# A change to a kernel

A Trainium2 kernel in Tile. Each change is traced through the code before it is run; then its result is given, and at the end why.

## The inputs

From the reference program:

~~~python
D_MODEL = 1024
BATCH = 1
SEQ = 512
DEPTH = 2
N_META = 16
Q_BLOCK = 128
GROUP_HEAD_DIM = 64
D_MIX = D_MODEL
ATTN_HEADS = 8
ATTN_HEAD_DIM = 64
D_ATTN = ATTN_HEADS * ATTN_HEAD_DIM
D_CONV = D_MIX // 4
D_SC = D_MIX - D_ATTN - D_CONV
CONV_KERNEL = 31
SC_KERNEL = 3
D_FF = 2816
FFN_KERNEL = 3
RMS_EPS = 1e-6
LN_EPS = 1e-5
IN_SPLITS = (D_ATTN, D_ATTN, D_ATTN, ATTN_HEADS,
             D_CONV, D_CONV,
             D_SC, D_SC, D_SC)
D_IN = sum(IN_SPLITS)
NEG_INF = -1e30
kernel_name = "hymba_style_fox_conformer_shortconv_hybrid"
_drawn_inputs = setup_inputs
def setup_inputs(seed: int = 0) -> dict:
    key = jax.random.key(seed)
    ks = jax.random.split(key, 20)
    f32 = jnp.float32
    def nrm(k, shape, scale):
        return jax.random.normal(k, shape, f32) * scale
    def gain(k, shape):
        return 1.0 + 0.05 * jax.random.normal(k, shape, f32)
    x = jax.random.normal(ks[0], (BATCH, SEQ, D_MODEL), f32)
    meta_tokens = nrm(ks[1], (N_META, D_MODEL), 1.0)
    col_scale = np.ones((D_IN,), np.float32)
    f0 = 3 * D_ATTN
    col_scale[f0:f0 + ATTN_HEADS] = 0.1
    w_in = nrm(ks[2], (DEPTH, D_MODEL, D_IN), D_MODEL ** -0.5) * jnp.asarray(col_scale)
    b_forget = jax.random.uniform(ks[3], (DEPTH, ATTN_HEADS), f32, 3.0, 6.0)
    return {
        "x": x,
        "meta_tokens": meta_tokens,
        "mix_pre_g": gain(ks[4], (DEPTH, D_MODEL)),
        "mix_post_g": gain(ks[5], (DEPTH, D_MODEL)),
        "w_in": w_in,
        "b_forget": b_forget,
        "a_dw_w": nrm(ks[6], (DEPTH, CONV_KERNEL, D_CONV), CONV_KERNEL ** -0.5),
        "a_dw_b": nrm(ks[7], (DEPTH, D_CONV), 0.02),
        "a_ln_g": gain(ks[8], (DEPTH, D_CONV)),
        "a_ln_b": nrm(ks[9], (DEPTH, D_CONV), 0.02),
        "a_pw_w": nrm(ks[10], (DEPTH, D_CONV, D_CONV), D_CONV ** -0.5),
        "sc_conv_w": nrm(ks[11], (DEPTH, SC_KERNEL, D_SC), SC_KERNEL ** -0.5),
        "head_g": gain(ks[12], (DEPTH, D_MIX)),
        "w_out": nrm(ks[13], (DEPTH, D_MIX, D_MODEL), D_MIX ** -0.5),
        "ffn_pre_g": gain(ks[14], (DEPTH, D_MODEL)),
        "ffn_post_g": gain(ks[15], (DEPTH, D_MODEL)),
        "ffn_w_up": nrm(ks[16], (DEPTH, D_MODEL, 2 * D_FF), D_MODEL ** -0.5),
        "ffn_conv_w": nrm(ks[17], (DEPTH, FFN_KERNEL, 2 * D_FF), FFN_KERNEL ** -0.5),
        "ffn_w_down": nrm(ks[18], (DEPTH, D_FF, D_MODEL), D_FF ** -0.5),
    }
def setup_inputs(seed=0):
    import zlib
    import numpy as np
    out = dict(_drawn_inputs(seed))
    spreads = {}
    factors = {'a_ln_b': 4.381}
    for name, (base, spread) in spreads.items():
        noise = np.random.default_rng([zlib.crc32(name.encode()), seed]).standard_normal(out[name].shape)
        drawn = base * np.exp(spread * noise) if base else spread * noise
        out[name] = __import__('jax').numpy.asarray(drawn.astype(out[name].dtype))
    for name, factor in factors.items():
        out[name] = (out[name] * factor).astype(out[name].dtype)
    return out
~~~

## The kernel

This version passes the check below. Parts that the changes do not touch are left out, as marked.

~~~python
from collections import deque
from contextlib import ExitStack
import concourse.bass as bass
import concourse.tile as tile
from concourse import mybir
from concourse._compat import with_exitstack
from concourse.masks import make_identity, make_upper_triangular
F32 = mybir.dt.float32
F32R = mybir.dt.float32r
BF16 = mybir.dt.bfloat16
AF = mybir.ActivationFunctionType
ALU = mybir.AluOpType
P = 128
D = 1024
KD = D // P
L = 528
N_META = 16
H = L // 2
# ... lines 19 to 21 left out
CK = 31
# ... lines 23 to 86 left out
def chunk_cols(c):
    return sum(n for _, n in c[4])
def wide_ids(chunks):
    out = set(range(1, FIRST["ffn_w_down"]))
    for i, c in enumerate(chunks):
        if c[0] == "w_out" or (c[0] == "ffn_w_down" and c[2] + c[3] == NF):
# ... lines 93 to 95 left out
            if m == KD - 1:
                out.update(range(i + 2, i + 1 + FIRST[c[0]]))
# ... lines 98 to 103 left out
    def __init__(self, time=None):
        self.time = time
# ... lines 106 to 115 left out
        if self.open or any(u.time is None for u in self.users):
            return None
        return max((u.time for u in self.users), default=0.0)
class Ring:
    def __init__(self, bufs, taken=()):
        bufs = range(bufs) if isinstance(bufs, int) else bufs
        self.slots = deque(Slot() for _ in range(len(bufs) - len(taken)))
# ... lines 123 to 127 left out
        slot.buf = self.slots.popleft().buf
        self.slots.append(slot)
class When:
    def __init__(self, get):
        self.get = get
    @property
    def time(self):
        toks = self.get()
        return None if toks is None else Flow.ready(toks)
# ... lines 137 to 148 left out
class Flow:
# ... lines 150 to 159 left out
    def op(self, eng, us, fn, after=(), prio=1, lat=0.0, takes=()):
        tok = Tok()
        self.n += 1
        waits = list(after) + [Head(r) for r, _ in takes]
        self.pend.setdefault(eng, []).append((prio, self.n, us, fn, waits, tok, lat, self.now, takes))
        self.free.setdefault(eng, 0.0)
        return tok
    def mm(self, us):
        self.pe += us
        return Tok(self.pe + 0.17)
    def thread(self, gen, first=False):
        self.threads.insert(0 if first else len(self.threads), [gen, [Tok(self.pe)]])
    def grab(self, ring, slot=None):
# ... lines 173 to 189 left out
        return all(t[0] in self.lasting for t in self.threads) and all(o[0] >= 2 for ops in self.pend.values() for o in ops)
    def run(self, stop=None):
        while True:
# ... lines 193 to 195 left out
            for eng, ops in self.pend.items():
                can = [(r + self.HOP, o) for o in ops if (r := self.ready(o[4], o[7])) is not None]
                if can:
                    start = max(self.free[eng], min(r for r, _ in can))
                    o = min((o[0], r, o[1], o) for r, o in can if r <= start)[3]
                    if o[0] >= self.yields:
                        soon = [(r, q[0], q[1], q) for r, q in can if q[0] < o[0] - 0.5 and r < start + 0.6 * o[2]]
                        if soon:
                            start, _, _, o = min(soon)
# ... lines 205 to 207 left out
            if can:
                start = max(self.pe, min(r for r, _ in can))
# ... lines 210 to 216 left out
            if eng is not None:
                self.pend[eng].remove(o)
                _, _, us, fn, _, tok, lat, _, takes = o
# ... lines 220 to 222 left out
                self.free[eng] = start + us
                tok.time = start + us + lat
# ... lines 225 to 245 left out
def tile_hybrid_trunk(ctx: ExitStack, tc: tile.TileContext, xT, wflat, pv_d, out):
# ... lines 247 to 249 left out
    def T(pool, shape, dt, tag, bufs=None):
        uid[0] += 1
        kw = {} if bufs is None else {"bufs": bufs}
        return pool.tile(list(shape), dt, tag=tag, name=f"{tag}_{uid[0]}", **kw)
    const = ctx.enter_context(tc.tile_pool(name="const", bufs=1))
    keep = ctx.enter_context(tc.tile_pool(name="keep", bufs=1))
    wp = ctx.enter_context(tc.tile_pool(name="wp", bufs=3))
# ... lines 257 to 305 left out
    flow = Flow()
# ... lines 307 to 309 left out
    def half_sl(hf):
        return slice(H * hf, H * (hf + 1))
    def load_h(pool, src, prio=0):
        t = T(pool, [P, KD, L], F32, "h", 1)
        at = {(hf, k0): flow.op("sp", dma_us(2 * H), lambda k0=k0, hf=hf: nc.sync.dma_start(
            t[:, k0:k0 + 2, half_sl(hf)], src[:, k0:k0 + 2, half_sl(hf)]), prio=prio + 3 * hf, lat=dma_lat(2 * H))
# ... lines 316 to 337 left out
        return T(wx[0], [P, WCHUNK], F32R, tag) if i in wide else T(wp, [P, CHUNK], F32R, tag)
    def prep_one():
# ... lines 340 to 345 left out
        raw = T(wp, [P, CHUNK], F32, "raw", 3)
        nc.sync.dma_start(raw[:, :sz], wflat[offs[i]:offs[i] + P * sz].rearrange("(p s) -> p s", p=P))
        hi, lo = wtile(i, "whi"), wtile(i, "wlo")
        nc.scalar.copy(hi[:, :sz], raw[:, :sz])
# ... lines 350 to 358 left out
    def split_ahead():
# ... lines 360 to 363 left out
        raw = T(wp, [P, CHUNK], F32, "raw", 3)[:, :z - a]
        nc.sync.dma_start(raw, wflat[offs[i]:offs[i] + P * sz].rearrange("(p s) -> p s", p=P)[:, a:z])
        hi, lo = (T(wx[0], [P, WCHUNK], F32R, tag)[:, :z - a] for tag in ("whi", "wlo"))
        nc.scalar.copy(hi, raw)
# ... lines 368 to 370 left out
    def prefetch(n):
        while wpos[0] < len(chunks):
            if wpos[0] not in wide and sum(i not in wide for i, _ in ready) >= n:
# ... lines 374 to 381 left out
    def act(us, fn, *after, **kw):
        return flow.op("act", us, fn, after, **kw)
    def dve(us, fn, *after, **kw):
        return flow.op("dve", us, fn, after, **kw)
    def gp(us, fn, *after, **kw):
        return flow.op("pool", us, fn, after, **kw)
    def dma(out, in_, *after, **kw):
        return flow.op("sp", 0.35, lambda: nc.sync.dma_start(out, in_), after, **kw)
    class Early:
# ... lines 391 to 394 left out
        def begin(self, hf, i, *after):
# ... lines 396 to 398 left out
            flow.thread(self.steps(hf, i, after))
            flow.lasting.append(flow.threads[-1][0])
        def steps(self, hf, i, after):
            a, z = self.spans[hf]
            halves = (hf,) if a >= H * hf and z <= H * (hf + 1) else (0, 1)
            there = {k: When(lambda k=k: [t for h in halves for t in self.y_at[k, h]]
# ... lines 405 to 426 left out
    split = {"rot": Ring(3), "wide": Ring(WIDE), "pw": [Ring(1) for _ in range(DEPTH)]}
# ... lines 428 to 430 left out
        flow.now = flow.pe = max([flow.now, flow.pe] + list(flow.free.values()))
# ... lines 432 to 447 left out
    def plan_block(i, prio):
# ... lines 449 to 452 left out
        slot = Slot()
# ... lines 454 to 463 left out
        def high():
            box["hi"] = wtile(i, "whi")
            nc.scalar.copy(box["hi"][:, :sz], box["raw"][:, :sz])
        def low():
            lo = wtile(i, "wlo")
            nc.vector.tensor_sub(lo[:, :sz], box["raw"][:, :sz], box["hi"][:, :sz].bitcast(F32))
# ... lines 470 to 481 left out
        got = flow.op(queue, dma_us(sz), load, behind if queue == "wdma" else (), prio=prio, lat=dma_lat(sz), takes=[(raws, slot)])
        if queue == "sp":
            behind[:] = [got]
        a = act(act_us(sz), high, got, *fetched, prio=prio, takes=[(ring, b.slot)])
        filled[:] = [a]
        b.tok = dve(dve_us(sz), low, a, prio=prio)
        slot.close(b.tok)
        coming.append((i, b))
    def blocks_w(n):
        return [coming.popleft()[1] for _ in range(n)]
# ... lines 492 to 509 left out
    class First:
# ... lines 511 to 514 left out
        def alone(self, hf, both, *ids):
            slots = [(yield from flow.grab(pring[0]["mm" if both else "s"], self.slot[hf, ids[0]]))]
            t = mmt(slots[0].buf) if both else psum[:, slots[0].buf]
            for j, i in enumerate(ids):
                self.ps[hf, i] = t[:, j, :self.n[hf]] if both else t[:, :self.n[hf]]
                yield [self.ws[i].tok]
                for k in range(KD):
                    yield [When(lambda: self.at.get((hf, k)))]
# ... lines 523 to 525 left out
        def steps(self, hf, *group):
# ... lines 527 to 538 left out
            for k in range(KD):
                yield [When(lambda: self.at.get((hf, k - k % 2)))]
# ... lines 541 to 548 left out
    class Norms:
# ... lines 550 to 559 left out
        def square(self, key, k, src, n, *after, prio=1):
            apart = self.alone.get(key, self.apart.get(key[0], 0))
            s = self.sums.setdefault(key, {"parts": {}})
            us = act_us(2 * n)
# ... lines 564 to 567 left out
            if k == 0:
                a = act(us, lambda: squares(lambda: T(self.pool, [P, 2, H], F32, "acc", 2)[:, :, :n]), *after,
                        prio=prio, takes=[(self.acc, slot)])
                s["acc"], s["at"] = box, a
            else:
                a = act(us, lambda: squares(lambda: self.c_tile(n)), *after, prio=prio, takes=[(self.c, slot)])
                if k < KD - 2 * apart:
                    s["at"] = dve(dve_us(2 * n), lambda: nc.vector.tensor_add(s["acc"]["c"], s["acc"]["c"], box["c"]),
                                  a, s["at"], prio=prio)
# ... lines 577 to 584 left out
            box, slot = {"tiles": (0,)}, Slot()
# ... lines 586 to 591 left out
        def factor(self, key, n, out=None):
# ... lines 593 to 597 left out
            for j in range(n_parts):
                yield [When(lambda: there(j))]
# ... lines 600 to 604 left out
                tiles = box.get("tiles", (0, 1))
# ... lines 606 to 611 left out
            us, vs = act_us(n), dve_us(n)
# ... lines 613 to 616 left out
            a = act(us, ln, tok, prio=-1, takes=[(self.rs, mine)])
            b = act(us, lambda: nc.scalar.activation(s["t"], s["t"], AF.Exp, scale=-0.5), a, prio=-1)
            c = act(us, lambda: nc.scalar.activation(s["r"], s["t"], AF.Square), b, prio=-1)
# ... lines 620 to 632 left out
    def pre_norm(norms, key, hg, hg_at, a, z, at, hf, prio):
# ... lines 634 to 636 left out
        def pair(k, prio):
# ... lines 638 to 641 left out
            c = act(act_us(2 * n), lambda: nc.scalar.copy(hi, y), f, prio=prio)
# ... lines 643 to 646 left out
    def post_norm(norms, key, nkey, h, h_at, a, z, yp, g, g_next, at, hf, prio, out_at, y_out, on_pe=()):
# ... lines 648 to 651 left out
        for k in on_pe:
            if k:
                slots = []
                for _ in range(2):
# ... lines 656 to 693 left out
        for k in on_pe:
# ... lines 695 to 698 left out
            out_at[hf, k] = act(act_us(2 * n), lambda k=k, t=t: nc.scalar.copy(h[:, k:k + 2, a:z], t),
# ... lines 700 to 704 left out
    class Front:
        def __init__(self, pool, first):
            self.pool, self.first, self.at = pool, first, {}
            self.conv, self.apads, self.sigs = [], [], []
            for j in range(2):
                self.sigs.append(T(pool, [P, L], F32, ("sccx", "cxp")[j]))
                apad = T(pool, [P, L + CK - 1], F32, "apad", 2)
                nc.gpsimd.memset(apad[:, :CK - 1], 0.0)
                self.apads.append(apad)
                self.conv.append(T(pool, [P, L], F32, "cacc", 2))
        def gated(self, hf, j, tok, rz=None, rz_at=None):
            first, us = self.first, act_us(H)
            sig = self.sigs[j][:, half_sl(hf)]
            gate, got = first.ps[hf, 2 * j], first.ps[hf, 2 * j + 1]
# ... lines 719 to 722 left out
            b = act(us, lambda: nc.scalar.activation(sig, src, AF.Exp, scale=-1.0), b)
            a = b if rz is None else a
            b = act(us, lambda: nc.scalar.activation(sig, sig, AF.Ln, bias=c_one), b)
            b = act(us, lambda: nc.scalar.activation(sig, sig, AF.Exp, scale=-1.0), b)
            if rz is not None:
                b = dve(dve_us(H), lambda: nc.vector.tensor_mul(sig, sig, rz), b, prio=0)
            self.at[hf, j] = d = dve(dve_us(H), lambda: nc.vector.tensor_mul(
                self.apads[j][:, CK - 1 + H * hf:CK - 1 + H * (hf + 1)], got, sig), b, prio=0)
            for i in range(2):
                first.slot[hf, 2 * j + i].close(a, d)
    def mixer(l, ypool, first, close_first, spans, front, rz0_at):
# ... lines 734 to 739 left out
        if not begun_front:
            front = Front(ms.enter_context(tc.tile_pool(name=f"mq{l}", bufs=1, reuse_waits="tile")), first)
        mq = front.pool
        mp = ms.enter_context(tc.tile_pool(name=f"mp{l}", bufs=1, reuse_waits="tile"))
# ... lines 744 to 746 left out
        conv, apads, gated_at, gated = front.conv, front.apads, front.at, front.gated
        def tap(j, i):
            src = apads[j][:, i:i + L]
            if i == 0:
                nc.vector.tensor_scalar(conv[j], in0=src, scalar1=col("a_dw_w", CK * j),
                                        scalar2=col("a_dw_b", j), op0=ALU.mult, op1=ALU.add)
            else:
                nc.vector.scalar_tensor_tensor(conv[j], in0=src, in1=conv[j], scalar=col("a_dw_w", CK * j + i),
                                               op0=ALU.mult, op1=ALU.add)
        taps = []
        def conv_taps():
            last = [gated_at[1, j] for j in range(2)]
            for i in range(CK):
                for j in range(2):
                    last[j] = dve(stt_us(L), lambda j=j, i=i: tap(j, i), last[j], prio=4 if i < CK - LATE else 0.5)
            taps.extend(last)
        def renorm(k):
            c = half_sl(0)
# ... lines 765 to 773 left out
            a = act(act_us(2 * H), lambda: nc.scalar.copy(hi, box["t"]), d, prio=1)
# ... lines 775 to 792 left out
        flow.thread(firsts())
        flow.run(lambda: not flow.threads)
        sc, sc_at = {}, {}
        def sc_c(j):
            t = sc[j] = T(mq, [P, L], F32, "sccx")
            def use(hf, ps, tok, rz=None):
                c = half_sl(hf)
# ... lines 800 to 802 left out
                    return [e]
                sc_at[j, "c", hf] = act(act_us(H), lambda: nc.scalar.copy(t[:, c], ps), tok)
                return [sc_at[j, "c", hf]]
            return use
        def sc_x(j):
            t = sc[j]
            cx = T(mq, [P, L + 2], F32, "cxp")
            nc.gpsimd.memset(cx[:, :2], 0.0)
            got = []
            def shift(i):
                if i == 2:
                    nc.vector.tensor_scalar(t, in0=cx[:, 2:], scalar1=col("sc_w", 3 * j + 2), scalar2=None, op0=ALU.mult)
                else:
                    nc.vector.scalar_tensor_tensor(t, in0=cx[:, i:i + L], scalar=col("sc_w", 3 * j + i), in1=t,
                                                   op0=ALU.mult, op1=ALU.add)
            def use(hf, ps, tok, rz=None):
                c = half_sl(hf)
                got.append(dve(dve_us(H), lambda: nc.vector.tensor_mul(cx[:, 2 + H * hf:2 + H * (hf + 1)], ps, t[:, c]),
                               tok, sc_at[j, "c", hf], prio=0))
                if hf:
                    d = got
                    for i in (2, 0, 1):
                        d = [dve(stt_us(L), lambda i=i: shift(i), *d, prio=3)]
                    sc_at[j, "x"] = d[0]
                return [got[-1]]
            return use
        def sc_b(j):
            t = sc[j]
            def use(hf, ps, tok):
                c = half_sl(hf)
                d = dve(dve_us(H), lambda: nc.vector.tensor_mul(t[:, c], ps, t[:, c]), tok, sc_at[j, "x"], prio=0)
                sc_at[j, "b", hf] = d
                if hf:
                    flow.thread(sc_norm(j), True)
                return [d]
            return use
        evacs = []
        for i, make in ((4, sc_c), (5, sc_x)):
            use = make(0)
            for hf in range(2):
                evacs += use(hf, first.ps[hf, i], first.tok[hf, 5], rz0 if hf == 0 else None)
        flow.run(lambda: all(t.time is not None for t in evacs + renormed + list(gated_at.values())))
        close_first()
        ap = ms.enter_context(tc.tile_pool(name=f"ap{l}", bufs=1, side="right", reuse_waits="tile"))
        banks = {"mm": Ring((0, 1)), "s1": Ring((3, 4)), "st": Ring((5, 6)), "acc": Ring((2, 7))}
        rings = {"p": Ring(NPT), "rs": Ring(2)}
        def bank(kind):
            slot = yield from flow.grab(banks[kind])
            return psum[:, slot.buf], slot
        def proj(use):
            blk = yield from flow_w()
            w = blk.w
            for hf in range(2):
                d, slot = yield from bank("mm")
                d = d[:, :H]
                for k in range(KD):
                    mm3({hf: d}, w, [k], u_rhs, start=k == 0, stop=k == KD - 1)
                    tok = flow.mm(3 * mm_us(H))
                    if k < KD - 1:
                        yield
                if hf:
                    blk.slot.close(tok)
                slot.close(*use(hf, d, tok))
                yield
        def ytiles(i):
            return (T(ypool, [P, L], F32R, f"yhi{i}"), T(ypool, [P, L], F32R, f"ylo{i}"))
        def rsq(x, slot, eps, tok, prio=1):
            mine = Slot()
            box = {}
            us = act_us(H)
            def ln():
                box["r"], box["t"] = (T(mp, [P, H], F32, f"rs_{i}", 2) for i in "rt")
                nc.scalar.activation(box["r"], x, AF.Ln, bias=c_eps[eps] if eps else 0.0)
            a = act(us, ln, tok, prio=prio, takes=[(rings["rs"], mine)])
            b = act(us, lambda: nc.scalar.activation(box["r"], box["r"], AF.Exp, scale=-0.5), a, prio=prio)
            c = act(us, lambda: nc.scalar.activation(box["t"], box["r"], AF.Square), b, prio=prio)
            d = dve(dve_us(H), lambda: nc.vector.scalar_tensor_tensor(
                box["t"], in0=x, scalar=eps, in1=box["t"], op0=ALU.add, op1=ALU.mult), c, prio=prio)
            slot.close(a, d)
            e = dve(dve_us(H), lambda: nc.vector.scalar_tensor_tensor(
                box["t"], in0=box["t"], scalar=3.0, in1=box["r"], op0=ALU.subtract, op1=ALU.mult), d, prio=prio)
            return box, mine, e
        def head_norm(i, yt, hf, x, slot, eps, tok):
            if hf == 0:
                y[i] = ytiles(i)
            yhi, ylo = y[i]
            c = half_sl(hf)
            box, mine, e = rsq(x, slot, eps, tok)
            f = dve(stt_us(H), lambda: nc.vector.scalar_tensor_tensor(
                yt[:, c], in0=yt[:, c], scalar=gcol("head_g", i), in1=box["t"], op0=ALU.mult, op1=ALU.mult), e)
            mine.close(f)
            g = act(act_us(H), lambda: nc.scalar.copy(yhi[:, c], yt[:, c]), f)
            d = dve(dve_us(H), lambda: nc.vector.tensor_sub(ylo[:, c], yt[:, c], yhi[:, c].bitcast(F32)), g)
            y_at[i, hf] = [g, d]
            return d
        def plain_head_norm(i, yt, sq, toks, waits=()):
            sqs = [act(act_us(H), lambda hf=hf: nc.scalar.activation(sq[:, half_sl(hf)], yt[:, half_sl(hf)], AF.Square),
                       toks[hf], *waits) for hf in range(2)]
            out = []
            for hf in range(2):
                yield [sqs[hf]]
                ps, slot = yield from bank("mm")
                nc.tensor.matmul(ps[:, :H], lhsT=bd, rhs=sq[:, half_sl(hf)], start=True, stop=True)
                out.append(head_norm(i, yt, hf, ps[:, :H], slot, RMS_EPS, flow.mm(4 * mm_us(H))))
                yield
            return out
        def sc_norm(j):
            sq = T(mq, [P, L + 2], F32, "cxp")[:, :L]
            yield from plain_head_norm(6 + j, sc[j], sq, [sc_at[j, "b", hf] for hf in range(2)])
            sc_done[j] = True
        sc_done = {}
        fx = T(ap, [P, 5, HEADS], F32, "fx")
        nc.gpsimd.memset(fx, 0.0)
        vals = T(ap, [P, 5, HEADS, DH], F32, "vals")
        nc.gpsimd.memset(vals[:, 4], 0.0)
        pw_place[0] = lambda: T(ap, [P, 1024], F32R, "pw")
        gt = T(ap, [P, 5, HEADS], F32, "gt")
        causal = T(ap, [P, 400], BF16, "causal")
        nc.gpsimd.memset(causal, 0.0)
        nc.gpsimd.affine_select(out=causal[:, 400 - P:], in_=causal[:, 400 - P:], compare_op=ALU.is_ge, fill=NEG, base=0,
                                pattern=[[-1, P]], channel_multiplier=1)
        kh = [[T(ap, [P, L], F32R, f"k{i}{p}") for p in range(2)] for i in range(4)]
        qh = [[T(ap, [P, L], F32R, f"q{i}{p}") for p in range(2)] for i in range(4)]
        def rows(hd):
            main = DH * (hd % 2)
            aux = DH - main
            return slice(main, main + DH), slice(aux, aux + DH), slice(aux + 32, aux + 33)
        for i in range(4):
            _, other, mrow = rows(i)
            aux = other.start
            mset(kh[i][0][other], 0.0)
            mset(kh[i][0][mrow], 1.0)
            mset(qh[i][0][aux:aux + 32], 1.0)
            mset(qh[i][0][aux + 32:aux + 64], 0.0)
        g_hl = [T(mp, [P, L], F32, "sq", 2)[:HEADS].bitcast(F32R) for _ in range(2)]
        pts = [T(ap, [P, P0[5]], F32, f"p{i}") for i in range(NPT)]
        for t in pts:
            nc.gpsimd.memset(t[:, P0[4]:], 0.0)
        v_at = {}
        def v_proj(j):
            blks = []
            for _ in range(2):
                blks.append((yield from flow_w()))
            wv = [b.w for b in blks]
            nw = wv[0][0].shape[-1]
            fs, vs = [], []
            def out(b, n, ps, tok):
                src = ps[:n, :256].rearrange("p (h d) -> p h d", d=DH)
                c = _COLS["b_forget"]
                a = act(act_us(256), lambda: nc.scalar.copy(vals[:n, b, 4 * j:4 * j + 4], src), tok)
                vs.append(a)
                if nw == 256:
                    return [a]
                fs.append(dve(0.2, lambda: nc.vector.tensor_add(fx[:n, b, :], ps[:n, 256:nw], pv[:n, c:c + HEADS]),
                              tok, prio=0))
                return [a, fs[-1]]
            for b in range(5):
                n = min(P, L - P * b)
                ps, slot = yield from bank("mm")
                for k in range(KD):
                    w = wv[k // 4]
                    for p, (wi, ui) in enumerate(((0, 0), (0, 1), (1, 0))):
                        nc.tensor.matmul(ps[:n, :nw],
                                         lhsT=(uhi, ulo)[ui][:, k, P * b:P * b + n],
                                         rhs=w[wi][:, k % 4, :],
                                         start=k == 0 and p == 0, stop=k == KD - 1 and p == 2)
                    tok = flow.mm(3 * mm_us(nw))
# ... lines 970 to 977 left out
            if nw > 256:
                flow.thread(forget_gate(fs), True)
        def forget_gate(toks):
# ... lines 981 to 1000 left out
            for b0, b1 in ((0, 3), (3, 5)):
# ... lines 1002 to 1008 left out
                a = act(act_us(w), lambda ps=ps, c=c, w=w: nc.scalar.copy(g_hl[0][:, c], ps[:HEADS, :w]),
# ... lines 1010 to 1026 left out
        def q_proj(j):
            free = [When(lambda hd=hd: st_at.get(hd)) for hd in (2 * j - 4, 2 * j - 3)] if j > 1 else [zero]
# ... lines 1029 to 1034 left out
            def low(hd, c, ps):
                main, other, _ = rows(hd)
# ... lines 1037 to 1039 left out
            def use(hf, ps, tok):
                out = []
                for hd in (2 * j, 2 * j + 1):
                    c = half_sl(hf)
# ... lines 1044 to 1054 left out
        def k_proj(j):
            def high(hd, c, ps):
                main = rows(hd)[0]
                nc.scalar.copy(kh[hd % 4][0][main, c], ps[main])
# ... lines 1059 to 1062 left out
            def use(hf, ps, tok):
                out = []
                for hd in (2 * j, 2 * j + 1):
                    c = half_sl(hf)
# ... lines 1067 to 1076 left out
            for hd in (2 * j, 2 * j + 1):
                main, other, _ = rows(hd)
# ... lines 1079 to 1083 left out
        def maxima():
            for hd in range(HEADS):
                yield [When(lambda: k_at.get(hd)), When(lambda: q_at[hd] if hd // 2 in k2_at else None),
                       When(lambda: gate_at.get(hd))] + ([When(lambda: begun.get(hd - 1))] if hd else [])
# ... lines 1088 to 1168 left out
        def weighing():
            flat = slice(N_META, L)
            for pr in range(HEADS // 2):
                pair = (2 * pr, 2 * pr + 1)
                yield [When(lambda: v_at.get(pr // 2))] + [When(lambda hd=hd: p_at.get((hd, "all"))) for hd in pair]
# ... lines 1174 to 1179 left out
                us = 0.18
                for b in range(5):
                    s0 = max(N_META, P * b)
                    val = lambda hd, b=b: vals[:, b, hd, :]
                    if b == 0:
                        both(z[:, :N_META], val, lambda hd: p_box[hd][:, :N_META], True, True)
                        us += 0.22
                    both(x[:, s0 - N_META:L - N_META], val,
                         lambda hd, b=b, s0=s0: p_box[hd][:, P0[b] + s0 - P * b:P0[b + 1]], b == 0, b == 4)
                    us += max(0.22, 4 * mm_us(L - s0))
# ... lines 1190 to 1194 left out
                us += 0.44 + 4 * mm_us(P - N_META) + 4 * mm_us(L - P)
                tok = flow.mm(us)
# ... lines 1197 to 1199 left out
                yt, sq = T(mp, [P, L], F32, "yta", 2), T(mp, [P, L], F32, "sq", 2)
                s2 = T(mp, [P, L], F32, "s2", 1)
                zq = T(mp, [P, 2 * N_META], F32, "zq", 2)
                waits = norm_at.get(pr - 2, [zero])
                w = L - N_META
                a = act(act_us(w), lambda: nc.scalar.activation(s2[:, flat], y[:, :w], AF.Square), tok, *s2_at, prio=0)
                c = act(act_us(w), lambda: nc.scalar.activation(sq[:, flat], x[:, :w], AF.Square), tok, *waits, prio=0)
                g = act(act_us(2 * N_META), lambda: nc.scalar.activation(zq, z[:, :2 * N_META], AF.Square), tok, prio=0)
                h0 = act(act_us(N_META), lambda: nc.scalar.copy(yt[:, :N_META], z[:, :N_META]), tok, *waits)
                h1 = act(act_us(w), lambda: nc.scalar.copy(yt[:, flat], x[:, :w]), tok, *waits)
                d0 = dve(0.19, lambda: nc.vector.tensor_add(sq[:, :N_META], zq[:, :N_META], zq[:, N_META:]), g, *waits, prio=0)
                d1 = dve(dve_us(w), lambda: nc.vector.tensor_add(sq[:, flat], sq[:, flat], s2[:, flat]), a, c, prio=0)
                y_slot.close(a)
                x_slot.close(c, h1)
                z_slot.close(g, h0)
                s2_at[:] = [d1]
                att[pr] = yt, sq
                acc_at[pr] = [h0, h1, d0, d1]
                yield
        s2_at = []
        def exponentials():
            for hd in range(HEADS):
                yield [When(lambda: max_at.get(hd)), When(lambda: q2_at.get(hd))]
                for b in range(5):
                    spans = [(0, N_META), (N_META, L)] if b == 0 else [(P * b, L)]
                    for s0, s1 in spans:
                        tok = yield from logits(hd, b, s0, s1)
                        begun[hd] = [tok]
                        if b == 4:
                            st_at[hd] = [tok]
                        yield
        def att_norms():
            for pr in range(HEADS // 2):
                yield [When(lambda: acc_at.get(pr))]
                yt, sq = att[pr]
                toks, out = [], []
                for hf in range(2):
                    ps, slot = yield from bank("s1")
                    nc.tensor.matmul(ps[:, :H], lhsT=bd, rhs=sq[:, half_sl(hf)], start=True, stop=True)
                    toks.append(flow.mm(4 * mm_us(H)))
                    out.append(head_norm(pr, yt, hf, ps[:, :H], slot, 0.0, toks[-1]))
                    yield
                norm_at[pr] = out + toks
        def conv_tail(blk):
            w = blk.w
            yield taps
            a2 = [ytiles(4), ytiles(5)]
            sq = [T(mq, [P, L + CK - 1], F32, "apad", 2) for _ in range(2)]
            us, vs = act_us(H), dve_us(H)
            at = {}
            for hf in range(2):
                c = half_sl(hf)
                ps, slot = yield from bank("mm")
                for j in range(2):
                    nc.tensor.matmul(ps[:, :H], lhsT=om_c, rhs=conv[j][:, c], start=j == 0, stop=j == 1)
                tok = flow.mm(8 * mm_us(H))
                subs = []
                for j in range(2):
                    subs.append(dve(vs, lambda j=j, ps=ps, c=c: nc.vector.tensor_sub(
                        conv[j][:, c], conv[j][:, c], ps[:, :H]), tok))
                    at[hf, j] = act(us, lambda j=j, c=c: nc.scalar.activation(sq[j][:, c], conv[j][:, c], AF.Square), subs[-1])
                slot.close(*subs)
                yield
            done = {}
            def silu(j, c, box, mine, e):
                n, s = conv[j][:, c], sq[j][:, c]
                f = dve(stt_us(H), lambda: nc.vector.scalar_tensor_tensor(
                    n, in0=n, scalar=gcol("a_ln_g", j), in1=box["t"], op0=ALU.mult, op1=ALU.mult), e)
                mine.use(f)
                f = dve(vs, lambda: nc.vector.tensor_scalar(n, in0=n, scalar1=col("a_ln_b", j), scalar2=None, op0=ALU.add), f)
                g = act(us, lambda: nc.scalar.activation(s, n, AF.Exp, scale=-1.0), f)
                g = act(us, lambda: nc.scalar.activation(s, s, AF.Ln, bias=c_one), g)
                g = act(us, lambda: nc.scalar.activation(s, s, AF.Exp, scale=-1.0), g)
                f = dve(vs, lambda: nc.vector.tensor_mul(n, n, s), g)
                g = act(us, lambda: nc.scalar.copy(a2[j][0][:, c], n), f)
                return dve(vs, lambda: nc.vector.tensor_sub(a2[j][1][:, c], n, a2[j][0][:, c].bitcast(F32)), g)
            for hf in range(2):
                c = half_sl(hf)
                yield [at[hf, 0], at[hf, 1]]
                ps, slot = yield from bank("mm")
                for j in range(2):
                    nc.tensor.matmul(ps[:, :H], lhsT=om_c, rhs=sq[j][:, c], start=j == 0, stop=j == 1)
                box, mine, e = rsq(ps[:, :H], slot, LN_EPS, flow.mm(8 * mm_us(H)))
# ... lines 1283 to 1306 stand in the diff
                    yield from v_proj(j)
                elif kind == "q":
                    yield from q_proj(j)
                elif kind == "k":
                    yield from k_proj(j)
                elif kind == "pw":
                    blk = yield from flow_w()
                    flow.thread(conv_tail(blk), True)
                else:
                    if j == 1 and kind == "sc_c":
                        yield [When(lambda: [zero] if 0 in sc_done else None)]
                    yield from proj({"sc_c": sc_c, "sc_x": sc_x, "sc_b": sc_b}[kind](j))
        over = set()
        def then(name, gen):
            yield from gen
            over.add(name)
            if over >= {"maxima", "fill"} and 0 not in early.t and name in ("maxima", "fill"):
                pair = list(banks["mm"].slots)
                banks["mm"].slots = banks["s1"].slots
                early.begin(0, PAIRS[0], *pair)
            if over == {"maxima", "fill", "exponentials"}:
                early.begin(1, PAIRS[1], *banks["st"].slots)
        for g in (then("maxima", maxima()), weighing(), att_norms(), then("exponentials", exponentials()),
                  then("fill", fill())):
            flow.thread(g)
        flow.run(lambda: len(over) == 3 and flow.settled())
        return y, y_at, early
    def finish(norms, h, h_at, spans, ks, rhs, y_at, yp, gpost, gpre, nsplit, first=None, rz=None, scaled=None,
               early=None):
        merge = rz is None
        ws = blocks_w(KD) if early is None else early.ws + blocks_w(KD - 2)
        if first is not None:
            first.ws = blocks_w(FIRST["ffn_w_down" if merge else "w_out"])
        n = [z - a for a, z in spans]
        out_at = {}
        def evac(m, hf, src, tok, slot):
            a, z = spans[hf]
            d = yp[:, m:m + 2, a:z]
            if merge:
                e = dve(dve_us(2 * n[hf]), lambda: nc.vector.tensor_add(d, d, src), tok, prio=0)
                slot.close(e)
                a = norms.square(("y", hf), m, d, n[hf], e, prio=0)
                y_out[hf, m] = [act(act_us(n[hf]) + 0.06, lambda i=i: nc.scalar.activation(
                    d[:, i, :], d[:, i, :], AF.Copy, scale=gpost[:, m + i:m + i + 1]), a, prio=0.6 * hf) for i in range(2)] if GA else []
                return
            es = [act(act_us(n[hf]) + 0.06, lambda i=i: nc.scalar.activation(
                d[:, i, :], src[:, i, :], AF.Copy, scale=gpost[:, m + i:m + i + 1]), tok, prio=0) for i in range(2)]
            slot.close(norms.square(("y", hf), m, src, n[hf], tok, prio=0), *es)
            y_out[hf, m] = es
        y_out = {}
        rz0_at = []
        alone = merge and first is None
        if alone:
            norms.alone["y", 1] = 1
        def evac_alone(m, i, src, tok):
            hf = 1
            a, z = spans[hf]
            d = yp[:, m + i, a:z]
            e = dve(dve_us(n[hf]), lambda: nc.vector.tensor_add(d, d, src), tok, prio=0)
            b = norms.square_alone(("y", hf), 1 + i, d, n[hf], e, prio=0)
            y_out.setdefault((hf, m), []).append(act(act_us(n[hf]) + 0.06, lambda: nc.scalar.activation(
                d, d, AF.Copy, scale=gpost[:, m + i:m + i + 1]), b, prio=0.6))
            return e
        def products():
            m1 = KD - nsplit
            for m0, z in [(m, m + 2) for m in range(0, m1, 2)] + [(m1, KD)]:
                for hf in range(2):
                    if m0 == 0 and early is not None:
                        yield [When(lambda: early.tok.get(hf))]
                        evac(0, hf, early.t[hf][:, :, :n[hf]], early.tok[hf][0], early.slot[hf])
                        continue
                    if m0 == 0:
                        if hf:
                            continue
                        slots = []
                        for _ in range(2):
                            slots.append((yield from flow.grab(pring[0]["mm"])))
                        t = [mmt(x.buf) for x in slots]
                        for group in (ks[:-1], ks[-1:]):
                            for h in range(2):
# ... lines 1387 to 1418 left out
        def ends(hf):
# ... lines 1420 to 1438 left out
        for hf in range(2):
            flow.thread(ends(hf))
        flow.thread(products())
        if first is not None:
            flow.thread(first_half(first, not merge))
# ... lines 1444 to 1465 left out
    ypool = ctx.enter_context(tc.tile_pool(name="yg", bufs=1))
# ... lines 1467 to 1469 left out
    front = Front(ms.enter_context(tc.tile_pool(name="mq0", bufs=1, reuse_waits="tile")), first)
    with tc.tile_pool(name="pre", bufs=2, reuse_waits="tile") as sp, tc.manual_schedule(engines=every):
# ... lines 1472 to 1492 left out
        for hf in range(2):
            for k in range(0, KD, 2):
                reads.setdefault((hf, k), []).append(
                    norms.square(("h", hf), k, h[:, k:k + 2, half_sl(hf)], H, h_at[hf, k], prio=0.3 + 0.3 * hf))
        def normed(hf, prio):
            c = half_sl(hf)
# ... lines 1499 to 1502 left out
            for k in range(0, KD, 2):
# ... lines 1504 to 1508 left out
                hi = act(act_us(2 * H), lambda k=k: nc.scalar.copy(uhi[:, k:k + 2, c], h[:, k:k + 2, c]), *f,
# ... lines 1510 to 1516 left out
        rz_at = When(lambda: [norms.sums["h", 0]["r_at"]] if "r_at" in norms.sums["h", 0] else None)
# ... lines 1518 to 1524 left out
        flow.thread(normed(0, 1.2))
        flow.thread(normed(1, 0.7))
        flow.thread(opening())
        flow.run(flow.settled)
        rz0_at = [norms.sums["h", 0]["r_at"]]
    for l in range(DEPTH):
# ... lines 1531 to 1546 left out
        with tc.tile_pool(name=f"fp{l}", bufs=2, reuse_waits="tile") as fp:
# ... lines 1548 to 1563 left out
            def scaled_half(hf, r_at):
                a, z = i_spans[hf]
                for i, t in enumerate(zs):
                    d = dve(dve_us(z - a), lambda i=i, t=t: nc.vector.tensor_mul(
                        t[:, off + a - i0:off + z - i0], first.ps[hf, i], rz[:, a:z]), r_at,
                        When(lambda i=i: [first.tok[hf, i]] if (hf, i) in first.tok else None), prio=hf)
# ... lines 1570 to 1592 left out
            def ffn_gate(f):
# ... lines 1594 to 1606 left out
                nc.scalar.copy(ghi, cs[0])
# ... lines 1608 to 1611 left out
            for part, nf in enumerate(PARTS):
# ... lines 1613 to 1626 left out
                if part < len(PARTS) - 1:
                    for m in range(KD):
# ... lines 1629 to 1636 left out
                        if part == 0:
                            nc.scalar.copy(d, src)
# ... lines 1639 to 1656 left out
def kernel(**inputs):
# ... lines 1658 to 1692 left out
    got = r.results[0]["out_0_dram"]
    return np.ascontiguousarray(got.transpose(2, 1, 0).reshape(1, L - N_META, D))
~~~

## The check

Each version is built for the chip and then run in the instruction-level simulator with its race detector on. The run must end, and the outputs must be finite and agree with the reference within bounds. A version can fail by a data race, a semaphore race, a deadlock, NaN or inf, wrong values, a read of memory that it has not written, or a refusal by the build. The simulator fills memory that was never written with NaN and refuses most reads of bytes that still belong to an earlier tile. Tile gives a tile its slot at its first write; tiles of one tag take their slots in the order in which the code first writes them, while other ready work may be reordered; a deadlock over slots is found when the kernel is built. The race detector takes semaphore waits and drains, with what follows from them, as order. Queue order serves between TensorE's matmuls and transposes, except in the row-tile case below; on another engine it does not order a compute instruction's write after an earlier compute instruction's read, whatever the distance. It also counts as data races, when nothing orders them, two engines on one PSUM bank and 32-partition quadrant, reads included; two matmuls from different row tiles of one tiling mode into one bank and quadrant; and two Pool instructions in which different Q7 cores both read or both write the same 16 partitions, the cores being counted from each operand's start partition. A wait on an engine's compute instruction covers its earlier compute instructions. Most reads of SBUF or PSUM bytes last written under another tensor's name are refused, padding included.

## Change 1, to the kernel above

~~~diff
--- before.py
+++ after.py
@@ -1283,24 +1283,24 @@
                 done[hf] = [silu(j, c, box, mine, e) for j in range(2)]
                 mine.close()
                 yield
-            yts, got = [], {}
-            ends = done[0] + done[1]
-            for m in range(2):
-                yield ends
-                yt = T(mq, [P, L], F32, "cacc", 2)
-                for hf in range(2):
+            got = {}
+            for hf in range(2):
+                yield done[hf]
+                if not hf:
+                    yts = [T(mq, [P, L], F32, "cacc", 2) for _ in range(2)]
+                    sqs = [T(mq, [P, L + CK - 1], F32, "apad", 2)[:, :L] for _ in range(2)]
+                    for m in range(2):
+                        flow.thread(plain_head_norm(4 + m, yts[m], sqs[m], [
+                            When(lambda m=m, h=h: [got[m, h]] if (m, h) in got else None) for h in range(2)]), True)
+                for m in range(2):
                     ps, slot = yield from bank("mm")
                     mm3({hf: ps[:, :H]}, w, range(2), lambda b, k, hf: a2[k][b][:, half_sl(hf)],
                         cols=slice(P * m, P * (m + 1)))
                     tok = flow.mm(6 * mm_us(H))
-                    got[m, hf] = act(us, lambda ps=ps, yt=yt, hf=hf: nc.scalar.copy(yt[:, half_sl(hf)], ps[:, :H]), tok)
+                    got[m, hf] = act(us, lambda ps=ps, m=m, hf=hf: nc.scalar.copy(yts[m][:, half_sl(hf)], ps[:, :H]), tok)
                     slot.close(got[m, hf])
                     yield
-                yts.append(yt)
             blk.slot.close(tok)
-            for m in range(2):
-                sq = T(mq, [P, L + CK - 1], F32, "apad", 2)[:, :L]
-                flow.thread(plain_head_norm(4 + m, yts[m], sq, [got[m, hf] for hf in range(2)]), True)
         def fill():
             for kind, j in mixer_steps()[2:]:
                 if kind == "v":
~~~

### Trace

1. The diff has one hunk, at the end of `conv_tail`.
   - `ends = done[0] + done[1]` is removed. The wait becomes `yield done[hf]`, inside a loop with hf outside and m inside.
   - The two `yts` (mq, tag `cacc`, 2 bufs, [128, 528] F32) and two `sqs` (tag `apad`, 2 bufs) are created when hf is 0.
   - The `plain_head_norm` threads for 4 and 5 start at that same point, with `When` tokens on `got`.
   - The copy lambda now binds m and uses `yts[m]`. `blk.slot.close(tok)` stays after the last product.

2. Names and shapes. `got` is filled under (m, hf), and each `When` binds m and h as defaults, so there is no late binding. `When` tokens inside an op's `after` already occur in `scaled_half`. `sqs` is sliced to `:L`, which matches `sq[:, half_sl(hf)]`. `yts` is assigned at hf=0 before any lambda runs. The norm matmul reads `sq` only after `yield [sqs[hf]]`, so its bytes are written first. These points close.

3. Product values. For hf=0, m=0 and 1, `mm3` reads `a2[k][b][:, 0:264]`, written by `silu(j, c, ...)` for hf=0. `done[0]` holds the final `tensor_sub` of both j, each of which follows the copy to `a2[j][0]`. For hf=1, `done[1]` does the same for columns 264 to 528. The four products cover all columns of both output tiles. `tok` at the end is the last of the four, so the weight slot closes after every use. The values are right if the order can be executed.

4. PSUM banks. Each product takes a slot of `banks["mm"]`, two slots in FIFO order, closed by the copy. The norm threads take one slot each and close it through `rsq`. No thread holds one slot while it asks for a second, so the ring alone gives no cycle.

5. Who holds tag `cacc`? In `Front`, `self.conv.append(T(pool, [P, L], F32, "cacc", 2))` runs for j=0 and 1, so both slots hold `conv[0]` and `conv[1]`. Both halves of the columns live in the same tile. `yts[0]` and `yts[1]` need these two slots, and each gets its slot at its first write, the ACT copy `got[m, 0]`. That copy must wait for a `conv` tile to be released, which means after every access to that tile, not only after those of half 0.

6. Which accesses to `conv` remain after `done[0]`? `silu(j, half_sl(1), ...)` works on `n = conv[j][:, 264:528]`: the DVE gain and add, the ACT `Exp` that reads n, the DVE `tensor_mul(n, n, s)`, the ACT `copy(a2[j][0][:, c], n)` and the closing DVE sub. The removed line `yield ends` placed all of them ahead of `got`. The new `yield done[0]` waits only for the first half, and no printed wait ties `got[0, 0]` to `done[1]`.

7. Is the second half always ahead anyway? Its chain starts later: `yield` separates the two variance matmuls, each counted as `8 * mm_us(H)`. Each half then puts 3 ACT operations in `rsq` and 4 per j in `silu`, so 11 on ACT, all default priority 1, in alternation with DVE. The halves interleave, with half 1 some steps behind. Between `done[0]` and the first copy lie one product of `6 * mm_us(H)`, 0.17 µs, the hops and a bank grab. The two times are close. Attention work with priority 0 on ACT and DVE stretches the lag of half 1, and the `rs` ring of two is shared with `head_norm`. The constants of the cost functions are left out, so the winner cannot be computed exactly, but nothing forces half 1 to finish first.

8. What follows if the copy is emitted first? `Flow.run` emits each operation at its chosen time, so the ACT queue would hold `copy(yts[0][:, 0:264])` ahead of half 1's `Exp` or `copy(a2[j][0])`. The copy waits for the release of a `conv` tile, which needs that later ACT instruction. The mixer is traced under `tc.manual_schedule(engines=every)`, which keeps ACT's instructions in the order emitted, so the later instruction cannot pass the waiting one. That is a cycle over a slot, found when the kernel is built. If only a DVE sub of half 1 were left, and no DVE work ahead of it waited for ACT work behind the copy, the copy would merely wait.

9. Tag `apad` has the same shape. The old `sq[j]` tiles hold both slots, and half 1's `silu` writes and reads `s = sq[j][:, 264:528]` with three ACT activations and one DVE multiply. The new `sqs[m]` is first written by the `Square` on `got[m, 0]`, again with only half 0 behind it. It follows the copy, so it is met second.

10. Tags `yhi4`, `ylo4`, `yhi5`, `ylo5`. `a2 = [ytiles(4), ytiles(5)]` takes them, and `head_norm` at hf=0 calls `ytiles(i)` again. The printed pool is `ypool` with `bufs=1`. The new `yhi4` is first written by `g` for half 0, several operations after `got[m, 0]`, while half 1's `mm3` must still read the old `a2`. Before the change all four products preceded the norms. Now a slow half 1 leaves the `a2` write on ACT behind `g`, a third chance of the same cycle, with a longer margin than the first two.

11. Could it surface as a race or as wrong data instead? The slots are Tile's, and a first write waits on the former tile's release, so overlapping bytes would be held back rather than overwritten. The two halves of `a2` are disjoint columns. No finite wrong value follows.

12. Weighing. The values, banks and names hold. The fault is that tiles which reuse the `cacc`, `apad` and `yhi`/`ylo` slots are now first written after half 0 only, while half 1 still uses the earlier tiles. Ranked first is the `cacc` copy on ACT, then the `apad` square, then the `yhi4` copy. It depends on a close schedule, so a pass remains possible. The forecast is a slot deadlock at build.

Verdict before the run: it deadlocks (chance of passing: 33 in 100).

### Result

The version deadlocked.

~~~text
DeadlockException: Deadlock detected!
Tile raw_320_2860 (needed by I-2861, InstDMACopy from kernel.py::460) is waiting for a slot of tag 'raw' of pool 'wp' (bufs=3); all of that tag's slots are held by raw_258_2319, raw_272_2473, raw_312_2797.
Tile yhi4_284_2581 (needed by I-2655, InstTensorCopy from kernel.py::894) is waiting for a slot of tag 'yhi4' of pool 'yg' (bufs=1); all of that tag's slots are held by yhi4_242_2228.
If the tiles on a line above must be live at the same time, raise bufs= for their tag or give some of them another tag.
  line 1690, in kernel: with tile.TileContext(nc, schedule_with_timeline_sim=True) as tc:
~~~

## Trying a fix

Step 10 found it: the ACT copy I-2655 first-writes yhi4_284_2581 while yhi4_242_2228, the `a2` tile, still awaits half 1's products; raw_320_2860 is likely stuck behind it. The repair below holds that copy until the products, and the first `cacc` copies until `done[1]` (steps 6, 8, 9).

~~~diff
--- before.py
+++ after.py
@@ -883,5 +883,5 @@
                 box["t"], in0=box["t"], scalar=3.0, in1=box["r"], op0=ALU.subtract, op1=ALU.mult), d, prio=prio)
             return box, mine, e
-        def head_norm(i, yt, hf, x, slot, eps, tok):
+        def head_norm(i, yt, hf, x, slot, eps, tok, free=()):
             if hf == 0:
                 y[i] = ytiles(i)
@@ -892,9 +892,9 @@
                 yt[:, c], in0=yt[:, c], scalar=gcol("head_g", i), in1=box["t"], op0=ALU.mult, op1=ALU.mult), e)
             mine.close(f)
-            g = act(act_us(H), lambda: nc.scalar.copy(yhi[:, c], yt[:, c]), f)
+            g = act(act_us(H), lambda: nc.scalar.copy(yhi[:, c], yt[:, c]), f, *free)
             d = dve(dve_us(H), lambda: nc.vector.tensor_sub(ylo[:, c], yt[:, c], yhi[:, c].bitcast(F32)), g)
             y_at[i, hf] = [g, d]
             return d
-        def plain_head_norm(i, yt, sq, toks, waits=()):
+        def plain_head_norm(i, yt, sq, toks, waits=(), free=()):
             sqs = [act(act_us(H), lambda hf=hf: nc.scalar.activation(sq[:, half_sl(hf)], yt[:, half_sl(hf)], AF.Square),
                        toks[hf], *waits) for hf in range(2)]
@@ -904,5 +904,5 @@
                 ps, slot = yield from bank("mm")
                 nc.tensor.matmul(ps[:, :H], lhsT=bd, rhs=sq[:, half_sl(hf)], start=True, stop=True)
-                out.append(head_norm(i, yt, hf, ps[:, :H], slot, RMS_EPS, flow.mm(4 * mm_us(H))))
+                out.append(head_norm(i, yt, hf, ps[:, :H], slot, RMS_EPS, flow.mm(4 * mm_us(H)), free))
                 yield
             return out
@@ -1292,5 +1292,6 @@
                     for m in range(2):
                         flow.thread(plain_head_norm(4 + m, yts[m], sqs[m], [
-                            When(lambda m=m, h=h: [got[m, h]] if (m, h) in got else None) for h in range(2)]), True)
+                            When(lambda m=m, h=h: [got[m, h]] if (m, h) in got else None) for h in range(2)],
+                            free=[When(lambda: [got[1, 1]] if (1, 1) in got else None)]), True)
                 for m in range(2):
                     ps, slot = yield from bank("mm")
@@ -1298,5 +1299,5 @@
                         cols=slice(P * m, P * (m + 1)))
                     tok = flow.mm(6 * mm_us(H))
-                    got[m, hf] = act(us, lambda ps=ps, m=m, hf=hf: nc.scalar.copy(yts[m][:, half_sl(hf)], ps[:, :H]), tok)
+                    got[m, hf] = act(us, lambda ps=ps, m=m, hf=hf: nc.scalar.copy(yts[m][:, half_sl(hf)], ps[:, :H]), tok, *done[1])
                     slot.close(got[m, hf])
                     yield
~~~

`got[1, 1]` follows all four products, so every reader of `a2` is issued before `yhi` and `ylo` are written anew. `done[1]` does the same for the `cacc` and `apad` tiles. The new risk is that both `mm` slots stay held until `done[1]`, but that chain already has its own bank and needs no further one. The norm closes its bank and `rs` slot before the delayed copy. Left-out scheduler lines remain the main doubt. Chance of passing: 85 in 100.

The patched version passed the check.

The run confirms the added waits together; no run tested the `*done[1]` hunk alone, and the patched version was not run on a chip. The message lists no `cacc` tile as waiting, so the `done[1]` wait is a guard that the runs do not show to be needed. The patch cures the fault and keeps half 0's products early. It starts the half-0 evacuation and norm only after both of half 1's `silu` chains. The reuse of a `cacc` slot would in any case have held the first copy until one of those chains ended, so most of that overlap was never to be had. Waiting on `got[1, 1]` adds that ACT copy to the order, where the product alone would serve.

## Why change 1 failed

A tag with one slot lets a second tile be written only after every access to the first, whatever columns either touches. Here each `mm3(..., range(2), ...)` reads both `a2` tiles, so all four products stand ahead of the first rewrite. ACT's order is fixed by `tc.manual_schedule(engines=every)`, so work behind a blocked copy stalls too. Before the change, the norm threads were started only after the four products, behind `yield ends`, and that protected the reuse.

On a chip. The build stops while the instructions are being ordered, so no program exists and nothing reaches a chip.

The trace in hindsight. The outcome was foreseen, but the ranking is not borne out. Step 10 holds the reported pair.

Step 12 ranks "first is the `cacc` copy on ACT", then the `apad` square, and step 10 gives the third chance "a longer margin than the first two". The message lists neither `cacc` nor `apad` as waiting, so in this schedule those two reuses did not block. The step 7 count recomputes: 3 plus 4 for each of two j is 11.

Step 7 rested on left-out cost constants, and the trace did not foresee the `raw` line. The patched version still reuses all three kinds of slot, with waits in front of them. The runs do not name the instruction that closes the cycle, so they do not confirm that it is the `a2` write which step 10 places behind `g`.

To carry over. When a change starts a consumer after the first half of a loop, list every tag it allocates again and check that no second-half access to the earlier tile has to wait for the first write of the new one, by data or by its place in an engine's queue, beginning with tags of one slot. Issuing all those accesses before that write is a sure way to meet this.
